# A change to a kernel

A Trainium2 kernel in raw Bass. Each change is traced through the code before it is run; then its result is given, and at the end why.

## The inputs

From the reference program:

~~~python
D_MODEL = 1024
BATCH = 1
SEQ = 1024
DEPTH = 1
CHUNK = 64
Q_BLOCK = 128
MIX_WIDTH = D_MODEL
MLA_HEADS = 4
QK_NOPE_DIM = 128
QK_ROPE_DIM = 64
V_HEAD_DIM = 128
Q_LORA_RANK = 256
KV_LORA_RANK = 128
MLA_WIDTH = MLA_HEADS * V_HEAD_DIM
POOL_WIDTH = MIX_WIDTH - MLA_WIDTH
POOL_WINDOWS = (2, 4, 8, 16)
POOL_GROUPS = len(POOL_WINDOWS)
POOL_GROUP_DIM = POOL_WIDTH // POOL_GROUPS
IN_COLS = Q_LORA_RANK + KV_LORA_RANK + QK_ROPE_DIM + POOL_WIDTH
D_FF = ((8 * D_MODEL + 3 * 256 - 1) // (3 * 256)) * 256
ROPE_THETA = 10000.0
EPS = 1e-6
SM_SCALE = (QK_NOPE_DIM + QK_ROPE_DIM) ** -0.5
N_MOD = 6
kernel_name = "hybrid_mla_pool_adaln_block"
_drawn_inputs = setup_inputs
def setup_inputs(seed: int = 0) -> dict:
    key = jax.random.key(seed)
    ks = jax.random.split(key, 24)
    f32 = jnp.float32
    nrm = lambda k, shape, s: jax.random.normal(k, shape, f32) * s
    gain = lambda k, shape: 1.0 + 0.05 * jax.random.normal(k, shape, f32)
    x = jax.random.normal(ks[0], (BATCH, SEQ, D_MODEL), f32)
    c = jax.random.normal(ks[1], (BATCH, D_MODEL), f32)
    offset = jax.random.randint(ks[2], (BATCH, 1), 0, 8192, dtype=jnp.int32)
    positions = offset + jnp.arange(SEQ, dtype=jnp.int32)[None, :]
    return {
        "x": x,
        "c": c,
        "positions": positions,
        "w_ada": nrm(ks[3], (DEPTH, D_MODEL, N_MOD * D_MODEL), 0.5 * D_MODEL ** -0.5),
        "b_ada": nrm(ks[4], (DEPTH, N_MOD * D_MODEL), 0.02),
        "g_mix": gain(ks[5], (DEPTH, D_MODEL)),
        "w_in": nrm(ks[6], (DEPTH, D_MODEL, IN_COLS), D_MODEL ** -0.5),
        "g_q": gain(ks[7], (DEPTH, Q_LORA_RANK)),
        "g_kv": gain(ks[8], (DEPTH, KV_LORA_RANK)),
        "w_uq": nrm(ks[9], (DEPTH, Q_LORA_RANK, MLA_HEADS, QK_NOPE_DIM + QK_ROPE_DIM), Q_LORA_RANK ** -0.5),
        "w_uk": nrm(ks[10], (DEPTH, KV_LORA_RANK, MLA_HEADS, QK_NOPE_DIM), KV_LORA_RANK ** -0.5),
        "w_uv": nrm(ks[11], (DEPTH, KV_LORA_RANK, MLA_HEADS, V_HEAD_DIM), KV_LORA_RANK ** -0.5),
        "w_pool": nrm(ks[12], (DEPTH, POOL_GROUPS, POOL_GROUP_DIM, POOL_GROUP_DIM), POOL_GROUP_DIM ** -0.5),
        "pool_scale": gain(ks[13], (DEPTH, POOL_WIDTH)),
        "w_o": nrm(ks[14], (DEPTH, MIX_WIDTH, D_MODEL), MIX_WIDTH ** -0.5),
        "g_ffn": gain(ks[15], (DEPTH, D_MODEL)),
        "w_gate": nrm(ks[16], (DEPTH, D_MODEL, D_FF), D_MODEL ** -0.5),
        "w_up": nrm(ks[17], (DEPTH, D_MODEL, D_FF), D_MODEL ** -0.5),
        "w_down": nrm(ks[18], (DEPTH, D_FF, D_MODEL), D_FF ** -0.5),
        "g_final": gain(ks[19], (D_MODEL,)),
    }
def setup_inputs(seed=0):
    import zlib
    import numpy as np
    out = dict(_drawn_inputs(seed))
    spreads = {}
    factors = {'g_mix': 5.294,
     'g_q': 8.0,
     'g_kv': 8.0,
     'w_uk': 2.846,
     'pool_scale': 5.703,
     'g_ffn': 3.862}
    for name, (base, spread) in spreads.items():
        noise = np.random.default_rng([zlib.crc32(name.encode()), seed]).standard_normal(out[name].shape)
        drawn = base * np.exp(spread * noise) if base else spread * noise
        out[name] = __import__('jax').numpy.asarray(drawn.astype(out[name].dtype))
    for name, factor in factors.items():
        out[name] = (out[name] * factor).astype(out[name].dtype)
    return out
~~~

## The kernel

This version passes the check below. Parts that the changes do not touch are left out, as marked.

~~~python
from contextlib import ExitStack
import numpy as np
import concourse.bass as bass
from concourse import mybir
ALU = mybir.AluOpType
ACT = mybir.ActivationFunctionType
AX = mybir.AxisListType
F32 = mybir.dt.float32
F32R = mybir.dt.float32r
BF16 = mybir.dt.bfloat16
I32 = mybir.dt.int32
P = 128
SEQ = 1024
D = 1024
KT = D // P
NT = SEQ // P
HALF = 512
HEADS = 4
NOPE = 128
ROPE = 64
RH = ROPE // 2
QR = 256
LAT = 128
VD = 128
TM = QR + LAT + ROPE
TMW = TM + ROPE
CHUNK = 64
GROUPS = 4
PADW = 16
DFF = 2816
FT = DFF // P
NC = FT // 2
EPS = 1e-6
SCALE = float((NOPE + ROPE) ** -0.5)
MASKED = -float(2.0 ** 100)
HI, LO = 0, 1
PASSES = ((HI, LO), (HI, HI), (LO, HI))
RSQRT_MAGIC = float(0x5F3759DF)
ROUND_MAGIC = float(3 * 2 ** 22)
N_ROWS = 48 + 8 + 8 + 4
ROW_MIX, ROW_FFN, ROW_POOL = 48, 56, 64
KB = 1024
def two_pi_parts():
    rest, parts = 2 * np.pi, []
    for _ in range(4):
        e = int(np.floor(np.log2(rest))) - 6
        part = float(np.floor(rest / 2.0 ** e) * 2.0 ** e)
        parts.append(part)
        rest -= part
    return parts + [float(np.float32(rest))]
def hybrid_block(nc, x, c, positions, w_ada, b_ada, g_mix, w_in, g_q, g_kv, w_uq, w_uk, w_uv,
# ... lines 52 to 55 left out
    nc.alloc_sbuf_tensor("arena", [P, (229344 - base) // 4], F32)
    def at(name, kb, shape, dt=F32):
        return nc.alloc_sbuf_tensor_at(name, shape, dt, offset=base + int(kb * KB))
    def sem(name):
        return enter(nc.semaphore(name))
    X = at("X", 0, [P, NT, D])
    PT = at("PT", 0, [P, 2, NT, HEADS, P], F32R)
    U = at("U", 0, [P, GROUPS, PADW + SEQ])
    UR = at("UR", 0, [P, GROUPS, PADW + SEQ], F32R)
    WIN = at("WIN", 16.25, [P, 2, PADW + SEQ])
    ropeK = at("ropeK", 16.25, [P, 2, NT, 2, RH])
    ropeQ = at("ropeQ", 16.25, [P, 2, HEADS, 2, RH])
    QRD = at("QRD", 18.25, [P, 2, HEADS, 2, ROPE])
    WP = at("WP", 24.5, [P, 2, GROUPS, P], F32R)
    WPraw = at("WPraw", 26.5, [P, GROUPS, P])
    HT = at("HT", 32, [P, 2, KT, SEQ], F32R)
    HTf = at("HTf", 64, [P, KT, SEQ])
    ADA0 = at("ADA0", 32, [P, 4, 4, HALF])
    QRAW = at("QRAW", 32, [P, NT, HEADS, ROPE])
    QN = at("QN", 40, [P, 2, 2, HALF], F32R)
    POOLHI = at("POOLHI", 64, [P, GROUPS, SEQ], F32R)
    QS = at("QS", 64, [P, HEADS, SEQ], F32R)
    WTM = at("WTM", 96, [P, 2, KT, TM], F32R)
    WTMraw = at("WTMraw", 110, [P, KT, TM])
    LT = at("LT", 96, [P, 3, 2, SEQ], F32R)
    PR = at("PR", 96, [P, HEADS, SEQ])
    WUV = at("WUV", 120, [P, 2, HEADS, VD], F32R)
    WUVraw = at("WUVraw", 122, [P, HEADS, VD])
    WU = at("WU", 124, [P, 2, 2, KT, P], F32R)
    WUraw = at("WUraw", 124, [P, 2, 2, KT, P])
    ADAS = at("ADAS", 124, [P, 4, 4, HALF])
# ... lines 87 to 89 left out
    WUQ = at("WUQ", 140, [P, 2, 2, HEADS, NOPE + ROPE], F32R)
    WUQraw = at("WUQraw", 146, [P, 2, HEADS, NOPE + ROPE])
    WUK = at("WUK", 152, [P, 2, HEADS, LAT], F32R)
    WUKraw = at("WUKraw", 152, [P, HEADS, NOPE])
    TMO = at("TMO", 156, [P, NT, TMW])
    JUNK = at("JUNK", 188, [P, SEQ])
    ACC = at("ACC", 172, [P, 2, HALF])
    OL = at("OL", 172, [P, 2, HALF], F32R)
    CKV = at("CKV", 176, [P, 2, NT, LAT], F32R)
    KRT = at("KRT", 184, [P, 2, SEQ], F32R)
    COS = at("COS", 192, [P, NT, RH])
    SIN = at("SIN", 193, [P, NT, RH])
    GQ = at("GQ", 194, [P, QR])
    GKV = at("GKV", 195, [P, LAT])
    ROWS = at("ROWS", 195.5, [P, P])
    ANG = at("ANG", 176, [P, NT, RH])
    TURN = at("TURN", 177, [P, NT, RH])
    SHALF = at("SHALF", 178, [P, NT, RH])
    SQUART = at("SQUART", 179, [P, NT, RH])
    SHROW = at("SHROW", 180, [P, 2, HALF])
# ... lines 110 to 120 left out
    MIX = [at("MIX0", 164, [P, HALF]), at("MIX1", 168, [P, HALF])]
    JUNK2 = at("JUNK2", 180, [P, SEQ])
    XN = at("XN", 184, [P, 2, D])
    ADA2 = at("ADA2", 180, [P, 2, 4, HALF])
    ACTS = at("ACTS", 96, [P, 4, 2, SEQ], F32R)
    WGU = at("WGU", 128, [P, 2, 2, 2, KT, P], F32R)
    WGUraw = at("WGUraw", 128, [P, 2, 2, 2, KT, P])
    WD = at("WD", 160, [P, 2, 2, D], F32R)
    WDraw = at("WDraw", 168, [P, 2, D])
    WD2 = at("WD2", 128, [P, 2, 2, D], F32R)
    WD2raw = at("WD2raw", 136, [P, 2, D])
    HID = at("HID", 176, [P, 2, HALF])
    IDENT = at("IDENT", 196, [P, P])
    ONES = at("ONES", 196.5, [P, P])
    MASKQ = at("MASKQ", 197, [P, P], BF16)
    MASKK = at("MASKK", 197.25, [P, P], BF16)
    o = 197.5
    def small(name, n, dt=F32):
        nonlocal o
        t = at(name, o, [P, n], dt)
        o += (4 * n + 31) // 32 * 32 / KB
        return t
    COLS = small("COLS", N_ROWS)
    MOD = small("MOD", 32)
    G1 = small("G1", KT)
    G2 = small("G2", KT)
    CT = small("CT", KT)
    CS = small("CS", KT)
    POSI = small("POSI", NT, I32)
    POSF = small("POSF", NT)
    FREQ = small("FREQ", RH)
    INV = small("INV", 16)
    SS = small("SS", 16)
    VAR = small("VAR", 16)
    RS = small("RS", 16)
    RT = small("RT", 16)
    RI = small("RI", 16, I32)
    VHALF = small("VHALF", 1)
    NEGM = small("NEGM", 32)
    SUM = small("SUM", 32)
    RSUM = small("RSUM", 32)
# ... lines 162 to 164 left out
    RS3 = small("RS3", NT)
    assert o <= 199.8
    GT1 = at("GT1", 199.8125, [P, D])
    GT2 = at("GT2", 203.8125, [P, D])
    PS = enter(nc.psum_tensor("PS", [P, 8, HALF], F32))
    names = """c_in rows_in pos_in freq_in gq_in gkv_in gt_in wp_in wuv_in wuq_in wuk_in gfin_in out_done
# ... lines 171 to 173 left out
        wu_hi wu_ready u_done u_out windowed pooled lt_T lt_hi lt_lo pool_hi pool_lo wp_hi wp_ready pm_done pm_y pm_hi pm_lo
        wuq_hi wuq_ready wukT wuk_hi wuk_ready wuv_hi wuv_ready
        qr_done qr_raw qr_rot qr_dup qr_T qr_hi qr_lo qn_done qn_hi qn_lo ql_done ql_hi ql_lo
        s_done negmax exp_done rsum p_norm p_T pt_hi pt_lo pv_done ol_hi ol_lo op_done y_hi y_lo
        wo_hi wo_ready mix_done mix_gated x_new ss2 rs2 xn2 t2 ev2 h2_hi h2_ready
        wgu_hi wgu_ready wd_fold wd_hi wd_ready gu_half silu hid act_hi act_ready
        d_bank d_free ss3 rs3 fin""".split()
    S = {n: sem(n) for n in names}
    x_in = [sem(f"x_in{t}") for t in range(NT)]
    sc1_in = [sem(f"sc1_in{i}") for i in range(4)]
    sh1_in = [sem(f"sh1_in{i}") for i in range(4)]
    ada_in = [sem(f"ada_in{i}") for i in range(2)]
    wtm_in = [sem(f"wtm_in{i}") for i in range(4)]
# ... lines 187 to 191 left out
    out_d = out.rearrange("b (t p) d -> (b t) p d", p=P)
# ... lines 193 to 199 left out
    DVE_CHUNKS = (2, 3, 4, 5, 6, 7, 8, 9, 10, 11)
    N_PIECES = 2 * len(DVE_CHUNKS)
    def ada_piece(j):
        if j < 4:
            return ADA0[:, j], sc1_in[j], 16
        ring = ADA1 if j < 8 else ADA2
        return ring[:, j % 2], ada_in[j % 2], 16 * ((j - 4) // 2 + 1)
    def ada_source(ch, kh):
        return ada_d[:, 4 * kh:4 * kh + 4, ch * HALF:(ch + 1) * HALF]
    def flat(ap):
        return ap.rearrange("p a b -> p (a b)")
    def tok(t):
        return slice(t * P, (t + 1) * P)
    def half(i):
        return slice(i * HALF, (i + 1) * HALF)
    BLOCKS = list(range(NT - 1, -1, -1))
    UNITS = [(n_, h, j0) for n_ in range(NT) for h in range(HEADS) for j0 in range(0, BLOCKS[n_] + 1, 4)]
    def units(n_, h):
        return [(q, j0, min(4, BLOCKS[n_] + 1 - j0)) for q, (a, b, j0) in enumerate(UNITS) if (a, b) == (n_, h)]
    def units_done(n_, h):
        return units(n_, h)[-1][0] + 1
    GORDER = list(range(GROUPS - 1, -1, -1))
# ... lines 222 to 224 left out
    def _(sp):
        def load_ada(j):
            buf, s, _ = ada_piece(j)
            if j == 4:
                sp.wait_ge(S["sh1_rows"], 1)
            elif j == 16:
                sp.wait_ge(S["t2"], NT)
            if j >= 4:
                sp.wait_ge(S["acc_done"], j - 1)
            sp.dma_start(buf, ada_source(DVE_CHUNKS[j // 2], j % 2)).then_inc(s, 16)
        sp.dma_start(CT[:], c.rearrange("b (p t) -> p (b t)", t=KT)).then_inc(S["c_in"], 16)
        def load_sh1(j):
            sp.dma_start(ADAS[:, j], ada_source(j // 2, j % 2)).then_inc(sh1_in[j], 16)
        def load_x(t):
            sp.dma_start(X[:, t, :], x_d[t]).then_inc(x_in[t], 16)
# ... lines 240 to 259 left out
        sp.wait_ge(S["gt_zero"], 1)
        sp.dma_start(GT1[0:1, :], b_ada[:, 2 * D:3 * D]).then_inc(S["gt_in"], 16)
        sp.dma_start(GT2[0:1, :], b_ada[:, 5 * D:6 * D]).then_inc(S["gt_in"], 16)
        def load_wu(i):
            g = GORDER[i]
            sp.dma_start(WUraw[:, i % 2, LO], win_d[:, :, TM + g * P:TM + (g + 1) * P]).then_inc(wu_in[i % 2], 16)
# ... lines 266 to 270 left out
        sp.wait_ge(S["t1"], NT)
        sp.dma_start(WPraw[:], w_pool.rearrange("l g c d -> c (l g) d")).then_inc(S["wp_in"], 16)
        load_ada(6)
        load_ada(7)
        sp.wait_ge(S["tm_done"], NT)
        sp.dma_start(WUVraw[:], w_uv.rearrange("l c h v -> c (l h) v")).then_inc(S["wuv_in"], 16)
        sp.wait_ge(S["acc_done"], 8)
        sp.dma_start(WUQraw[:], wuq_d).then_inc(S["wuq_in"], 16)
        sp.dma_start(WUKraw[:], w_uk.rearrange("l c h d -> c (l h) d")).then_inc(S["wuk_in"], 16)
        for i in (2, 3):
            sp.wait_ge(S["u_done"], 2 * (i - 1))
            load_wu(i)
        sp.wait_ge(S["ql_done"], 8)
        for i in range(4):
            sp.dma_start(WO0raw[:, 2 * i:2 * i + 2, :], wo_d[:, 2 * i:2 * i + 2, half(0)]).then_inc(wo_in[i], 16)
        for n_, tiles in ((4, (7, 6, 3, 2)), (NT, (5, 4))):
            sp.wait_ge(S["pv_done"], n_)
            for t in tiles:
# ... lines 289 to 298 left out
        def load_wgu(f, s):
            sp.dma_start(WGUraw[:, s, LO, 0], gate_d[:, :, bass.ds(f * P, P)]).then_inc(wgu_in[s], 16)
            sp.dma_start(WGUraw[:, s, LO, 1], up_d[:, :, bass.ds(f * P, P)]).then_inc(wgu_in[s], 16)
        def load_wd(i, buf=WDraw):
            sp.dma_start(buf[:], down_d[:, bass.ds(2 * i, 2), :]).then_inc(wd_in, 16)
# ... lines 304 to 307 left out
        load_wd(0)
        sp.dma_start(GT1[:], g_final.partition_broadcast(P)).then_inc(S["gfin_in"], 16)
        def chunk_loads(i):
            for s in range(2):
                sp.wait_ge(S["gu_half"], 4 * i + s + 3)
                load_wgu(2 * i + 2 + s, s)
            if not isinstance(i, int) or i > 0:
                sp.wait_ge(S["d_bank"], 16 * i)
                load_wd(i)
        for j in range(16, N_PIECES):
# ... lines 318 to 322 left out
        chunk_loads(NC - 2)
        sp.wait_ge(S["gu_half"], 4 * (NC - 1) + 3)
        sp.wait_ge(S["wd_fold"], NC - 1)
        load_wd(NC - 1, WD2raw)
        for t in range(NT):
            sp.wait_ge(S["fin"], t + 1)
            sp.dma_start(out_d[t], X[:, t, :]).then_inc(S["out_done"], 16)
        sp.wait_ge(S["out_done"], 16 * NT)
    @block.gpsimd
    def _(pool):
        n = 0
        def then(ins):
            nonlocal n
            n += 1
            ins.then_inc(S["pool_step"], 1)
            pool.wait_ge(S["pool_step"], n)
# ... lines 339 to 357 left out
        def wu_hi(g):
            pool.wait_ge(wu_in[g % 2], 16 * (g // 2 + 1))
            pool.tensor_scalar(flat(WU[:, g % 2, HI]), flat(WUraw[:, g % 2, LO]), 1.0, 0.0, ALU.mult, ALU.add).then_inc(S["wu_hi"], 1)
# ... lines 361 to 370 left out
        both = TMO[:, :, QR + LAT:TMW].rearrange("p t (c a d) -> p t c a d", c=2, a=2)
        def twice(ap):
            return ap.rearrange("p t (o d) -> p t o d", o=1).broadcast_to([P, NT, 2, RH])
# ... lines 374 to 423 left out
        def x_add(m, c_, t):
            pool.wait_ge(S["mix_gated"], m + 1)
            if c_ == 0:
                pool.wait_ge(x_in[t], 32)
            pool.tensor_tensor(X[:, t, half(c_)], X[:, t, half(c_)], MIX[m % 2][:], ALU.add).then_inc(S["x_new"], 1)
        for m, t in enumerate(BLOCKS):
            x_add(m, 0, t)
        def h2_hi(t):
            pool.wait_ge(S["ev2"], t + 1)
            pool.tensor_scalar(HT[:, HI, :, tok(t)], HTf[:, :, tok(t)], 1.0, 0.0, ALU.mult, ALU.add).then_inc(S["h2_hi"], 1)
        def wd_fold(i, buf=WDraw):
            pool.wait_ge(wd_in, 16 * i + 16)
            for r in range(2):
                ins = pool.tensor_tensor(buf[:, r], buf[:, r], GT2[:], ALU.mult)
            ins.then_inc(S["wd_fold"], 1)
# ... lines 439 to 444 left out
        pool.wait_ge(S["gt_ready"], 4)
        wd_fold(0)
        wd_fold(1)
        with pool.Fori(2, NC - 1) as i:
            wd_fold(i)
        wd_fold(NC - 1, WD2raw)
    @block.scalar
    def _(act):
        act.wait_ge(S["c_in"], 16)
        act.activation(CS[:], CT[:], ACT.Silu).then_inc(S["act_silu"], 1)
        act.wait_ge(S["ang_ready"], 1)
        act.activation(SHALF[:], ANG[:], ACT.Sin, scale=0.5)
        act.activation(SQUART[:], ANG[:], ACT.Sin, scale=0.25).then_inc(S["sin_ready"], 1)
        def squares1(t):
            act.wait_ge(x_in[t], 16)
            act.activation(JUNK[:], X[:, t, :], ACT.Square, accum_out=SS[:, t:t + 1]).then_inc(S["ss1"], 1)
            act.wait_ge(S["ss1"], t + 1)
        def modulate1(t):
            act.wait_ge(S["t1"], t + 1)
            act.wait_ge(S["modcols"], 1)
            for k in range(KT):
                last = act.activation(HTf[:, k, tok(t)], PS[:, 2 * (t % 2) + k // 4, (k % 4) * P:(k % 4 + 1) * P],
                                      ACT.Identity, scale=G1[:, k:k + 1], bias=MOD[:, k:k + 1])
            last.then_inc(S["hmod"], 1)
        def tm_out(t):
            act.wait_ge(S["tm_done"], t + 1)
            b = 4 + t % 2
            act.activation(TMO[:, t, 0:TM], PS[:, b, 0:TM], ACT.Copy)
            act.activation(JUNK2[:, 0:QR], PS[:, b, 0:QR], ACT.Square, accum_out=SS[:, t:t + 1])
            act.activation(JUNK2[:, QR:QR + LAT], PS[:, b, QR:QR + LAT], ACT.Square,
                           accum_out=SS[:, 8 + t:9 + t]).then_inc(S["tm_out"], 1)
            act.wait_ge(S["tm_out"], t + 1)
        squares1(0)
        act.wait_ge(S["sh1_rows"], 1)
        act.activation(SHROW[0:1], PS[0:1, 4:6, :], ACT.Copy).then_inc(S["sh1_out"], 1)
        for t in range(1, 4):
            squares1(t)
# ... lines 482 to 489 left out
        def u_out(i):
            g = GORDER[i]
            for hf in range(2):
                act.wait_ge(S["u_done"], 2 * i + hf + 1)
                act.activation(U[:, g, PADW + hf * HALF:PADW + (hf + 1) * HALF], PS[:, hf, :], ACT.Copy).then_inc(S["u_out"], 1)
        def lt_hi(t):
            act.wait_ge(S["lt_T"], t + 1)
            b = 2 + t % 2
            act.activation(LT[:, :, HI, tok(t)], PS[:, b, 0:3 * P].rearrange("p (k n) -> p k n", k=3), ACT.Copy)
            act.activation(KRT[:, HI, tok(t)], PS[:, b, 3 * P:], ACT.Copy).then_inc(S["lt_hi"], 1)
        def pooled_hi(i):
            g = GORDER[i]
            act.wait_ge(S["pooled"], i + 1)
            act.wait_ge(S["u_done"], 2 * GROUPS)
            act.activation(POOLHI[:, g], U[:, g, PADW:], ACT.Copy).then_inc(S["pool_hi"], 1)
        u_out(0)
        u_out(1)
# ... lines 507 to 519 left out
        def pm_y(m):
            g, hf = GORDER[m // 2], m % 2
            act.wait_ge(S["pm_done"], m + 1)
            act.activation(HTf[:, 4 + g, half(hf)], PS[:, m % 2, :], ACT.Copy,
                           scale=COLS[:, ROW_POOL + g:ROW_POOL + g + 1]).then_inc(S["pm_y"], 1)
        def ql_hi(i):
            hf, h = 1 - i // 4, i % 4
            act.wait_ge(S["ql_done"], i + 1)
            act.activation(QLhi[:, h, half(hf)], PS[:, 6 + i % 2, :], ACT.Copy).then_inc(S["ql_hi"], 1)
        def qr_twice(i):
            act.wait_ge(S["qr_rot"], i + 1)
            act.activation(QRD[:, i % 2, :, 1], QRD[:, i % 2, :, 0], ACT.Copy).then_inc(S["qr_dup"], 1)
# ... lines 532 to 535 left out
        for i, t in enumerate(BLOCKS):
# ... lines 537 to 543 left out
            act.wait_ge(S["pm_y"], 8)
            act.activation(HT[:, HI, 4 + g, half(hf)], HTf[:, 4 + g, half(hf)], ACT.Copy).then_inc(S["pm_hi"], 1)
            act.wait_ge(S["qr_T"], i + 1)
            act.activation(QS[:, :, tok(t)], PS[:, 2 + i % 2, :].rearrange("p (h n) -> p h n", h=HEADS), ACT.Copy).then_inc(S["qr_hi"], 1)
            if i < NT - 2:
                qr_twice(i + 2)
        ql_hi(7)
        def softmax_exp(n_, b, h):
            m = 4 * n_ + h
            act.wait_ge(S["negmax"], m + 1)
            if n_ >= 1:
                act.wait_ge(S["p_T"], units_done(n_ - 1, h))
            sl = 2 * (h % 2)
            act.activation(PR[:, h, 0:(b + 1) * P], flat(PS[:, sl:sl + 2, :])[:, 0:(b + 1) * P], ACT.Exp,
                           scale=SCALE, bias=NEGM[:, m:m + 1], accum_out=SUM[:, m:m + 1]).then_inc(S["exp_done"], 1)
        def normalise(m):
            if m < 0:
                return
            h, b = m % 4, BLOCKS[m // 4]
            act.wait_ge(S["rsum"], m + 1)
            act.activation(PR[:, h, 0:(b + 1) * P], PR[:, h, 0:(b + 1) * P], ACT.Copy, scale=RSUM[:, m:m + 1]).then_inc(S["p_norm"], 1)
        def turned_hi(n_, h):
            for q, j0, nj in units(n_, h):
                act.wait_ge(S["p_T"], q + 1)
                if h == 0 and n_ >= 1:
                    act.wait_ge(S["pv_done"], n_)
                act.activation(PT[:, HI, j0:j0 + nj, h, :],
                               PS[:, 4 + q % 2, 0:nj * P].rearrange("p (j n) -> p j n", j=nj), ACT.Copy).then_inc(S["pt_hi"], 1)
        def latent_hi(n_):
            act.wait_ge(S["pv_done"], n_ + 1)
            if n_ >= 1:
                act.wait_ge(S["op_done"], n_)
            act.activation(OL[:, HI], PS[:, 6, :], ACT.Copy).then_inc(S["ol_hi"], 1)
        def out_hi(n_):
            act.wait_ge(S["op_done"], n_ + 1)
            act.activation(HT[:, HI, 0:HEADS, tok(BLOCKS[n_])], PS[:, 7, :].rearrange("p (h n) -> p h n", h=HEADS),
                           ACT.Copy).then_inc(S["y_hi"], 1)
        for n_ in range(NT):
            for h in range(HEADS + 1):
# ... lines 583 to 598 left out
        for k in WO1_ORDER:
            act.wait_ge(wo_in[k % 4], 48)
            act.activation(WOhi[1][k], WOraw[1][k], ACT.Copy).then_inc(S["wo_hi"], 1)
        def squares2(t):
            act.wait_ge(S["x_new"], NT + t + 1)
            if t == 0:
                act.wait_ge(S["acc_done"], 16)
            act.activation(JUNK2[:], X[:, t, :], ACT.Square, accum_out=SS2[:, t:t + 1]).then_inc(S["ss2"], 1)
            act.wait_ge(S["ss2"], t + 1)
        def modulate2(t):
            act.wait_ge(S["t2"], t + 1)
            act.wait_ge(S["modcols"], 2)
            for k in range(KT):
                bank = 4 + 2 * (t % 2) + k // 4
                last = act.activation(HTf[:, k, tok(t)], PS[:, bank, (k % 4) * P:(k % 4 + 1) * P], ACT.Identity,
                                      scale=G2[:, k:k + 1], bias=MOD[:, 16 + k:17 + k])
            last.then_inc(S["ev2"], 1)
        def wgu_hi(i, s):
            act.wait_ge(wgu_in[s], 32 * i + 32)
            act.activation(WGU[:, s, HI].rearrange("p a k n -> p (a k n)"),
                           WGUraw[:, s, LO].rearrange("p a k n -> p (a k n)"), ACT.Copy).then_inc(S["wgu_hi"], 1)
        def wd_hi(i, rows=WD, raw=WDraw):
            act.wait_ge(S["wd_fold"], i + 1)
            act.activation(flat(rows[:, HI]), flat(raw[:]), ACT.Copy).then_inc(S["wd_hi"], 1)
        for t in range(NT):
            squares2(t)
# ... lines 625 to 630 left out
        def chunk_act(i, par, more=True):
            first = isinstance(i, int) and i == 0
            if not first:
                wgu_hi(i, 1)
            for hf in range(2):
                for s in range(2):
                    m = 4 * i + 2 * hf + s
                    act.wait_ge(S["gu_half"], m + 1)
                    if not isinstance(m, int) or m >= 2:
                        act.wait_ge(S["act_ready"], m - 1)
                    act.activation(HID[:, s], PS[:, 2 * s, :], ACT.Silu).then_inc(S["silu"], 1)
                    act.wait_ge(S["hid"], m + 1)
                    act.activation(ACTS[:, 2 * par + s, HI, half(hf)], HID[:, s], ACT.Copy).then_inc(S["act_hi"], 1)
                    if hf == 1 and s == 0:
                        if not first:
                            wd_hi(i - 1)
            if more:
                wgu_hi(i + 1, 0)
        chunk_act(0, 0)
        with act.Fori(0, (NC - 3) // 2) as j:
            for par in (1, 0):
                chunk_act(2 * j + (1 if par else 2), par)
        chunk_act(NC - 2, (NC - 2) % 2)
        chunk_act(NC - 1, (NC - 1) % 2, more=False)
        wd_hi(NC - 1, WD2, WD2raw)
        for t in range(NT):
            act.wait_ge(S["d_free"], 4 + 16 * (NC - 1) + 2 * t + 2)
            act.activation(JUNK2[:], X[:, t, :], ACT.Square, accum_out=SS3[:, t:t + 1]).then_inc(S["ss3"], 1)
            act.wait_ge(S["ss3"], t + 1)
    @block.vector
    def _(dve):
        n = 0
        def then(ins):
            nonlocal n
            n += 1
            ins.then_inc(S["dve_step"], 1)
            dve.wait_ge(S["dve_step"], n)
        def inverse_root(res, ss, cols, width, done):
            v, r, rt, ri = VAR[:, 0:cols], RS[:, 0:cols], RT[:, 0:cols], RI[:, 0:cols]
            if res is not None:
                r = res
            then(dve.tensor_scalar(v, ss, 1.0 / width, EPS, ALU.mult, ALU.add))
            if cols == 1:
                dve.tensor_scalar(VHALF[:], v, -0.5, None, ALU.mult)
            then(dve.tensor_scalar(ri, v.bitcast(I32), 1, None, ALU.logical_shift_right))
            then(dve.tensor_scalar(r.bitcast(I32), ri, -1.0, RSQRT_MAGIC, ALU.mult, ALU.add))
            for step in range(3):
                if cols == 1:
                    then(dve.tensor_scalar(rt, r, r, VHALF[:], ALU.mult, ALU.mult))
                else:
                    then(dve.tensor_tensor(rt, r, r, ALU.mult))
                    then(dve.scalar_tensor_tensor(rt, rt, -0.5, v, ALU.mult, ALU.mult))
                ins = dve.scalar_tensor_tensor(r, rt, 1.5, r, ALU.add, ALU.mult)
                if step < 2:
                    then(ins)
            ins.then_inc(done, 1)
        def accumulate(j):
            buf, s, v = ada_piece(j)
            o_, kh = divmod(j, 2)
            ch = DVE_CHUNKS[o_]
            dve.wait_ge(s, v)
            gate_sum = ch in (4, 5, 10, 11)
            if gate_sum:
                dve.wait_ge(S["gt_in"], 32)
                acc = (GT1 if ch < 6 else GT2)[:, half(ch % 2)]
            else:
                acc = ACC[:, ch % 2]
                if kh == 0 and o_ >= 2:
                    dve.wait_ge(S["colsum"], o_ - 1)
            for t in range(4):
                cs = CS[:, 4 * kh + t:4 * kh + t + 1]
                if not gate_sum and kh == 0 and t == 0:
                    ins = dve.tensor_scalar(acc, buf[:, t, :], cs, None, ALU.mult)
                else:
                    ins = dve.scalar_tensor_tensor(acc, buf[:, t, :], cs, acc, ALU.mult, ALU.add)
                if t < 3:
                    then(ins)
            ins.then_inc(S["acc_done"], 1)
            dve.wait_ge(S["acc_done"], j + 1)
        def xn1(t):
            dve.tensor_scalar(X[:, t, :], X[:, t, :], RS[:, t:t + 1], None, ALU.mult).then_inc(S["xn1"], 1)
        def lo(out_, full, hi, ready):
            dve.tensor_tensor(out_, full, hi.bitcast(F32), ALU.subtract).then_inc(ready, 1)
# ... lines 714 to 732 left out
        def roots1(t0):
            dve.wait_ge(S["ss1"], t0 + 2)
            inverse_root(RS[:, t0:t0 + 2], SS[:, t0:t0 + 2], 2, D, S["rs1"])
            dve.wait_ge(S["rs1"], t0 // 2 + 1)
            xn1(t0)
            xn1(t0 + 1)
        def h_lo(t):
            dve.wait_ge(S["h_hi"], t + 1)
            lo(HT[:, LO, :, tok(t)], HTf[:, :, tok(t)], HT[:, HI, :, tok(t)], S["h_ready"])
# ... lines 742 to 745 left out
        dve.scalar_tensor_tensor(G1[:], MOD[:, 8:16], 1.0, COLS[:, ROW_MIX:ROW_MIX + 8], ALU.add, ALU.mult).then_inc(S["modcols"], 1)
# ... lines 747 to 751 left out
        for t0 in range(0, NT, 2):
# ... lines 753 to 756 left out
        def wu_lo(g):
            dve.wait_ge(S["wu_hi"], g + 1)
            lo(flat(WU[:, g % 2, LO]), flat(WUraw[:, g % 2, LO]), flat(WU[:, g % 2, HI]), S["wu_ready"])
        def gate(n_):
            dve.wait_ge(S["colsum"], (3, 4, 9, 10)[n_])
            gt = GT1 if n_ < 2 else GT2
            dve.tensor_copy(gt[:, half(n_ % 2)], PS[:, 6 + n_ % 2 if n_ < 2 else 4 + n_ % 2, :]).then_inc(S["gt_ready"], 1)
# ... lines 764 to 790 left out
        def lt_lo(t):
            dve.wait_ge(S["lt_hi"], t + 1)
            b = 2 + t % 2
            dve.tensor_tensor(LT[:, :, LO, tok(t)], PS[:, b, 0:3 * P].rearrange("p (k n) -> p k n", k=3),
                              LT[:, :, HI, tok(t)].bitcast(F32), ALU.subtract)
            lo(KRT[:, LO, tok(t)], PS[:, b, 3 * P:], KRT[:, HI, tok(t)], S["lt_lo"])
        def pooled(i):
            g = GORDER[i]
            dve.wait_ge(S["windowed"], i + 1)
            sums = WIN[:, (0, 1, 0, 1)[g], PADW:]
            dve.scalar_tensor_tensor(U[:, g, PADW:], sums, 1.0 / 2 ** (g + 1), U[:, g, PADW:],
                                     ALU.mult, ALU.subtract).then_inc(S["pooled"], 1)
# ... lines 803 to 826 left out
        def pm_lo(m):
            g, hf = GORDER[m // 2], m % 2
            dve.wait_ge(S["pm_hi"], m + 1)
            lo(HT[:, LO, 4 + g, half(hf)], HTf[:, 4 + g, half(hf)], HT[:, HI, 4 + g, half(hf)], S["pm_lo"])
        def ql_lo(i):
            hf, h = 1 - i // 4, i % 4
            dve.wait_ge(S["ql_hi"], i + 1)
            lo(QLlo[:, h, half(hf)], PS[:, 6 + i % 2, :], QLhi[:, h, half(hf)], S["ql_lo"])
# ... lines 835 to 844 left out
        def row_max(n_, h):
            m = 4 * n_ + h
            dve.wait_ge(S["s_done"], m + 1)
            sl = 2 * (h % 2)
            then(dve.tensor_reduce(NEGM[:, m:m + 1], flat(PS[:, sl:sl + 2, :])[:, 0:(BLOCKS[n_] + 1) * P], AX.X, ALU.max))
            dve.tensor_scalar(NEGM[:, m:m + 1], NEGM[:, m:m + 1], -SCALE, None, ALU.mult).then_inc(S["negmax"], 1)
        def inv_sum(m):
            if m < 0:
                return
            dve.wait_ge(S["exp_done"], m + 1)
            dve.reciprocal(RSUM[:, m:m + 1], SUM[:, m:m + 1]).then_inc(S["rsum"], 1)
        def turned_lo(n_, h):
            for q, j0, nj in units(n_, h):
                dve.wait_ge(S["pt_hi"], q + 1)
                dve.tensor_tensor(PT[:, LO, j0:j0 + nj, h, :],
                                  PS[:, 4 + q % 2, 0:nj * P].rearrange("p (j n) -> p j n", j=nj),
                                  PT[:, HI, j0:j0 + nj, h, :].bitcast(F32), ALU.subtract).then_inc(S["pt_lo"], 1)
        def latent_lo(n_):
            dve.wait_ge(S["ol_hi"], n_ + 1)
            lo(OL[:, LO], PS[:, 6, :], OL[:, HI], S["ol_lo"])
        def out_lo(n_):
            dve.wait_ge(S["y_hi"], n_ + 1)
            t = tok(BLOCKS[n_])
            lo(HT[:, LO, 0:HEADS, t], PS[:, 7, :].rearrange("p (h n) -> p h n", h=HEADS), HT[:, HI, 0:HEADS, t], S["y_lo"])
        for n_ in range(NT):
# ... lines 870 to 884 left out
        def wo_lo(j):
            k = WO1_ORDER[j]
            dve.wait_ge(S["wo_hi"], KT + j + 1)
            lo(WOlo[1][k], WOraw[1][k], WOhi[1][k], S["wo_ready"])
        def gated(m, c_):
            dve.wait_ge(S["mix_done"], m + 1)
            if m >= 2:
                dve.wait_ge(S["x_new"], m - 1)
            dve.tensor_tensor(MIX[m % 2][:], PS[:, m % 4, :], GT1[:, half(c_)], ALU.mult).then_inc(S["mix_gated"], 1)
        for m in range(NT):
            gated(m, 0)
# ... lines 896 to 900 left out
            if m >= 2:
                accumulate(6 + m)
        def wgu_lo(i, s):
            dve.wait_ge(S["wgu_hi"], 2 * i + s + 1)
            dve.tensor_tensor(WGU[:, s, LO].rearrange("p a k n -> p (a k n)"),
                              WGUraw[:, s, LO].rearrange("p a k n -> p (a k n)"),
                              WGU[:, s, HI].bitcast(F32).rearrange("p a k n -> p (a k n)"), ALU.subtract).then_inc(S["wgu_ready"], 1)
        def h2_lo(t):
            dve.wait_ge(S["h2_hi"], t + 1)
            lo(HT[:, LO, :, tok(t)], HTf[:, :, tok(t)], HT[:, HI, :, tok(t)], S["h2_ready"])
        def xn2(t):
            dve.wait_ge(S["ss2"], t + 1)
            inverse_root(RS2[:, t:t + 1], SS2[:, t:t + 1], 1, D, S["rs2"])
            dve.wait_ge(S["rs2"], t + 1)
            if t >= 2:
                dve.wait_ge(S["t2"], t - 1)
            dve.tensor_scalar(XN[:, t % 2], X[:, t, :], RS2[:, t:t + 1], None, ALU.mult).then_inc(S["xn2"], 1)
        for t in range(NT):
            gated(NT + t, 1)
            if t < 2:
                accumulate(14 + t)
            if t == 2:
                dve.wait_ge(S["colsum"], 8)
                then(dve.tensor_tensor(MOD[:, 16:32], PS[:, 7, 16:32], COLS[:, 24:40], ALU.add))
                dve.scalar_tensor_tensor(G2[:], MOD[:, 24:32], 1.0, COLS[:, ROW_FFN:ROW_FFN + 8],
                                         ALU.add, ALU.mult).then_inc(S["modcols"], 1)
            if t >= 1:
                xn2(t - 1)
            if t >= 3:
                h2_lo(t - 3)
            if t == 6:
                wgu_lo(0, 0)
        xn2(NT - 1)
        h2_lo(NT - 3)
        wgu_lo(0, 1)
        h2_lo(NT - 2)
        h2_lo(NT - 1)
        def hid(m, r):
            dve.wait_ge(S["silu"], m + 1)
            dve.tensor_tensor(HID[:, r], HID[:, r], PS[:, 2 * r + 1, :], ALU.mult).then_inc(S["hid"], 1)
        def act_lo(m, r, slot, hf):
            dve.wait_ge(S["act_hi"], m + 1)
            lo(ACTS[:, slot, LO, half(hf)], HID[:, r], ACTS[:, slot, HI, half(hf)], S["act_ready"])
        def wd_lo(i, rows=WD, raw=WDraw):
            dve.wait_ge(S["wd_hi"], i + 1)
            lo(flat(rows[:, LO]), flat(raw[:]), flat(rows[:, HI]), S["wd_ready"])
        def add_down(i, wgu_next=False):
            for m in range(2 * NT):
                if m == 3 and wgu_next:
                    wgu_lo(i + 2, 0)
                t, c_ = divmod(m, 2)
                dve.wait_ge(S["d_bank"], 16 * i + m + 1)
                dve.tensor_tensor(X[:, t, half(c_)], PS[:, 4 + m % 4, :], X[:, t, half(c_)], ALU.add).then_inc(S["d_free"], 1)
        def chunk_dve(i, par, more=True):
            first = isinstance(i, int) and i == 0
            if not first:
                wgu_lo(i, 1)
            for hf in range(2):
                for s in range(2):
                    m = 4 * i + 2 * hf + s
                    hid(m, s)
                    act_lo(m, s, 2 * par + s, hf)
                    if hf == 1 and s == 0 and not first:
                        wd_lo(i - 1)
                    if first and m < 2:
                        accumulate(16 + 2 * m)
                        accumulate(17 + 2 * m)
            if first:
                wgu_lo(i + 1, 0)
            else:
                add_down(i - 1, wgu_next=more)
        chunk_dve(0, 0)
        gate(2)
        gate(3)
        dve.sem_inc(S["d_free"], 4)
        with dve.Fori(0, (NC - 3) // 2) as j:
            for par in (1, 0):
                chunk_dve(2 * j + (1 if par else 2), par)
        chunk_dve(NC - 2, (NC - 2) % 2)
        chunk_dve(NC - 1, (NC - 1) % 2, more=False)
        wd_lo(NC - 1, WD2, WD2raw)
        def finish(t0, n_):
            dve.wait_ge(S["ss3"], t0 + n_)
            inverse_root(RS3[:, t0:t0 + n_], SS3[:, t0:t0 + n_], n_, D, S["rs3"])
            dve.wait_ge(S["gfin_in"], 16)
            for t in range(t0, t0 + n_):
                if t == t0:
                    dve.wait_ge(S["rs3"], {0: 1, 2: 2, 4: 3, 6: 4, 7: 5}[t])
                dve.scalar_tensor_tensor(X[:, t, :], X[:, t, :], RS3[:, t:t + 1], GT1[:], ALU.mult, ALU.mult).then_inc(S["fin"], 1)
        for m in range(2 * NT):
            t, c_ = divmod(m, 2)
            dve.wait_ge(S["d_bank"], 16 * (NC - 1) + m + 1)
            dve.tensor_tensor(X[:, t, half(c_)], PS[:, 4 + m % 4, :], X[:, t, half(c_)], ALU.add).then_inc(S["d_free"], 1)
            if m in (5, 9, 13):
                finish((m - 5) // 2, 2)
        finish(6, 1)
        finish(7, 1)
    @block.tensor
    def _(pe):
        def product(ps, terms):
            terms = list(terms)
            for n_, (l, r) in enumerate(terms):
                ins = pe.matmul(ps, l, r, start=(n_ == 0), stop=(n_ == len(terms) - 1))
            return ins
        pe.wait_ge(S["pool_const"], 1)
        def col_sum(o_):
            ch = DVE_CHUNKS[o_]
            pe.wait_ge(S["acc_done"], 2 * o_ + 2)
            if ch in (4, 5, 10, 11):
                gt, bank = (GT1, 6 + ch % 2) if ch < 6 else (GT2, 4 + ch % 2)
                if ch == 4:
                    pe.wait_ge(S["modcols"], 1)
                pe.matmul(PS[:, bank, :], ONES[:], gt[:, half(ch % 2)], start=True, stop=True).then_inc(S["colsum"], 1)
                return
            col = 4 * ch if ch < 4 else 16 + 4 * (ch - 6)
            for j in range(4):
                ins = pe.matmul(PS[:, 7, col + j:col + j + 1], ACC[:, ch % 2, j * P:(j + 1) * P], ONES[:, 0:1], start=True, stop=True)
            ins.then_inc(S["colsum"], 1)
# ... lines 1019 to 1033 left out
        def turn_x1(t):
            pe.wait_ge(S["xn1"], t + 1)
            if t >= 2:
                pe.wait_ge(S["hmod"], t - 1)
            for k in range(KT):
                ins = pe.transpose(PS[:, 2 * (t % 2) + k // 4, (k % 4) * P:(k % 4 + 1) * P], X[:, t, k * P:(k + 1) * P], IDENT[:])
            ins.then_inc(S["t1"], 1)
# ... lines 1041 to 1051 left out
        def pool_group(i):
            pe.wait_ge(S["wu_ready"], i + 1)
            for hf in range(2):
                if i >= 1:
                    pe.wait_ge(S["u_out"], 2 * i - 1 + hf)
                product(PS[:, hf, :], [(WU[:, i % 2, a, k, :], HT[:, b, k, half(hf)]) for k in range(KT) for a, b in PASSES]
                        ).then_inc(S["u_done"], 1)
        def turn_latents(t):
            pe.wait_ge(S["tm_norm"], NT)
            pe.wait_ge(S["kr_ready"], 1)
            if t >= 2:
                pe.wait_ge(S["lt_lo"], t - 1)
            for i, c0 in enumerate((0, P, QR, QR + LAT)):
                ins = pe.transpose(PS[:, 2 + t % 2, i * P:(i + 1) * P], TMO[:, t, c0:c0 + P], IDENT[:])
            ins.then_inc(S["lt_T"], 1)
# ... lines 1067 to 1097 left out
        def q_nope(i):
            hf, h = 1 - i // 4, i % 4
            if i == 0:
                pe.wait_ge(S["wuk_ready"], 1)
            if i >= 2:
                pe.wait_ge(S["qn_lo"], i - 1)
            product(PS[:, 4 + i % 2, :], [(WUQ[:, a, k, h, 0:NOPE], LT[:, k, b, half(hf)]) for k in range(2) for a, b in PASSES]
                    ).then_inc(S["qn_done"], 1)
        def q_latent(i):
            h = i % 4
            if i == 0:
                pe.wait_ge(S["gt_ready"], 2)
            pe.wait_ge(S["qn_lo"], i + 1)
            if i >= 2:
                pe.wait_ge(S["ql_lo"], i - 1)
            product(PS[:, 6 + i % 2, :], [(WUK[:, a, h, :], QN[:, i % 2, b, :]) for a, b in PASSES]).then_inc(S["ql_done"], 1)
        def turn_rope(i):
            pe.wait_ge(S["qr_dup"], i + 1)
            pe.wait_ge(S["qr_raw"], NT)
            if i >= 2:
                pe.wait_ge(S["qr_lo"], i - 1)
            for h in range(HEADS):
                ins = pe.transpose(PS[:, 2 + i % 2, h * P:(h + 1) * P], QRD[:, i % 2, h].rearrange("p a d -> p (a d)"), IDENT[:])
            ins.then_inc(S["qr_T"], 1)
# ... lines 1122 to 1127 left out
        QL = (QLhi, QLlo)
# ... lines 1129 to 1150 left out
        def turn_p(n_, h):
            pe.wait_ge(S["p_norm"], 4 * n_ + h + 1)
            for q, j0, nj in units(n_, h):
                if q >= 2:
                    pe.wait_ge(S["pt_lo"], q - 1)
                for j in range(nj):
                    ins = pe.transpose(PS[:, 4 + q % 2, j * P:(j + 1) * P], PR[:, h, (j0 + j) * P:(j0 + j + 1) * P], IDENT[:])
                ins.then_inc(S["p_T"], 1)
        def values(n_):
            b = BLOCKS[n_]
            pe.wait_ge(S["ckv_ready"], 1)
            pe.wait_ge(S["pt_lo"], units_done(n_, HEADS - 1))
            if n_ >= 1:
                pe.wait_ge(S["ol_lo"], n_)
            product(PS[:, 6, :], [(CKV[:, a_, j, :], PT[:, b_, j].rearrange("p h n -> p (h n)"))
                                  for j in range(b + 1) for a_, b_ in PASSES]).then_inc(S["pv_done"], 1)
        def up_values(n_):
            pe.wait_ge(S["wuv_ready"], 1)
            pe.wait_ge(S["ol_lo"], n_ + 1)
            if n_ >= 1:
                pe.wait_ge(S["y_lo"], n_)
            for h in range(HEADS):
                ins = product(PS[:, 7, h * P:(h + 1) * P], [(WUV[:, a_, h, :], OL[:, b_, h * P:(h + 1) * P]) for a_, b_ in PASSES])
            ins.then_inc(S["op_done"], 1)
        for n_ in range(NT):
# ... lines 1176 to 1185 left out
        def mix(m):
# ... lines 1187 to 1194 left out
                pe.wait_ge(S["mix_gated"], m - 3)
            W = {HI: WOhi[c_], LO: WOlo[c_]}
            product(PS[:, m % 4, :], [(HT[:, a_, k, tok(t)], W[b_][k]) for k in range(KT) for a_, b_ in PASSES]
                    ).then_inc(S["mix_done"], 1)
        def turn_x(t):
            pe.wait_ge(S["xn2"], t + 1)
            if t >= 2:
                pe.wait_ge(S["ev2"], t - 1)
            for k in range(KT):
                ins = pe.transpose(PS[:, 4 + 2 * (t % 2) + k // 4, (k % 4) * P:(k % 4 + 1) * P], XN[:, t % 2, k * P:(k + 1) * P], IDENT[:])
            ins.then_inc(S["t2"], 1)
        mix(0)
        up_values(NT - 2)
# ... lines 1208 to 1210 left out
        for m in range(2, 2 * NT):
            mix(m)
            if m in (5, 7, 8, 10):
                col_sum({5: 4, 7: 5, 8: 6, 10: 7}[m])
            if m >= NT + 2:
                turn_x(m - NT - 2)
        turn_x(NT - 2)
        def gate_up(i, s, hf, first=False):
            if hf == 0:
                pe.wait_ge(S["wgu_ready"], 2 * i + s + 1)
            m = 4 * i + 2 * hf + s
            if not first:
                pe.wait_ge(S["hid"], m - 1)
            for a in range(2):
                ins = product(PS[:, 2 * s + a, :], [(WGU[:, s, w_, a, k, :], HT[:, h_, k, half(hf)])
                                                    for k in range(KT) for w_, h_ in PASSES])
            ins.then_inc(S["gu_half"], 1)
        def down(i, par, rows=WD):
            pe.wait_ge(S["wd_ready"], i + 1)
            pe.wait_ge(S["act_ready"], 4 * i + 4)
            for m in range(2 * NT):
                t, c_ = divmod(m, 2)
                pe.wait_ge(S["d_free"], 16 * i + m + 1)
                product(PS[:, 4 + m % 4, :], [(ACTS[:, 2 * par + s, a_, tok(t)], rows[:, b_, s, half(c_)])
                                              for s in range(2) for a_, b_ in PASSES]).then_inc(S["d_bank"], 1)
        pe.wait_ge(S["h2_ready"], 4)
        for s in range(2):
            pe.wait_ge(S["mix_gated"], 2 * NT - 2 + 2 * s)
            gate_up(0, s, 0, first=True)
            if s == 0:
                turn_x(NT - 1)
        pe.wait_ge(S["h2_ready"], NT)
        for s in range(2):
            gate_up(0, s, 1)
        col_sum(8)
        col_sum(9)
        def chunk_pe(i, par):
            for hf in range(2):
                for s in range(2):
                    gate_up(i, s, hf)
            down(i - 1, 1 - par)
# ... lines 1252 to 1258 left out
_INS = ["x", "c", "positions", "w_ada", "b_ada", "g_mix", "w_in", "g_q", "g_kv", "w_uq", "w_uk", "w_uv",
        "w_pool", "pool_scale", "w_o", "g_ffn", "w_gate", "w_up", "w_down", "g_final"]
def kernel(**inputs):
# ... lines 1262 to 1265 left out
    for name in _INS:
        a = np.ascontiguousarray(inputs[name])
        arrays[f"in_{name}"] = a
        args.append(nc.dram_tensor(f"in_{name}", a.shape, mybir.dt.from_np(a.dtype), kind="ExternalInput").ap())
    f = np.power(10000.0, -np.arange(RH) / RH).astype(np.float32)
    arrays["freqs"] = f
    args.append(nc.dram_tensor("freqs", f.shape, F32, kind="ExternalInput").ap())
    args.append(nc.dram_tensor("out", (1, SEQ, D), F32, kind="ExternalOutput").ap())
# ... lines 1274 to 1277 left out
~~~

## The check

Each version is built for the chip and then run in the instruction-level simulator with its race detector on. The run must end, and the outputs must be finite and agree with the reference within bounds. A version can fail by a data race, a semaphore race, a deadlock, NaN or inf, wrong values, a read of memory that it has not written, or a refusal by the build. The simulator fills memory that was never written with NaN and refuses most reads of bytes that still belong to an earlier tile.

## Change 1, to the kernel above

~~~diff
--- before.py
+++ after.py
@@ -129,6 +129,7 @@
     WDraw = at("WDraw", 168, [P, 2, D])
     WD2 = at("WD2", 128, [P, 2, 2, D], F32R)
     WD2raw = at("WD2raw", 136, [P, 2, D])
+    XG = at("XG", 32, [P, NT, D])
     HID = at("HID", 176, [P, 2, HALF])
     IDENT = at("IDENT", 196, [P, P])
     ONES = at("ONES", 196.5, [P, P])
@@ -177,7 +178,7 @@
         s_done negmax exp_done rsum p_norm p_T pt_hi pt_lo pv_done ol_hi ol_lo op_done y_hi y_lo
         wo_hi wo_ready mix_done mix_gated x_new ss2 rs2 xn2 t2 ev2 h2_hi h2_ready
         wgu_hi wgu_ready wd_fold wd_hi wd_ready gu_half silu hid act_hi act_ready
-        d_bank d_free ss3 rs3 fin""".split()
+        d_bank d_free ss3 rs3 x_gain fin""".split()
     S = {n: sem(n) for n in names}
     x_in = [sem(f"x_in{t}") for t in range(NT)]
     sc1_in = [sem(f"sc1_in{i}") for i in range(4)]
@@ -274,12 +275,13 @@
         load_ada(7)
         sp.wait_ge(S["tm_done"], NT)
         sp.dma_start(WUVraw[:], w_uv.rearrange("l c h v -> c (l h) v")).then_inc(S["wuv_in"], 16)
+        sp.wait_ge(S["u_done"], 2)
+        load_wu(2)
         sp.wait_ge(S["acc_done"], 8)
         sp.dma_start(WUQraw[:], wuq_d).then_inc(S["wuq_in"], 16)
         sp.dma_start(WUKraw[:], w_uk.rearrange("l c h d -> c (l h) d")).then_inc(S["wuk_in"], 16)
-        for i in (2, 3):
-            sp.wait_ge(S["u_done"], 2 * (i - 1))
-            load_wu(i)
+        sp.wait_ge(S["u_done"], 4)
+        load_wu(3)
         sp.wait_ge(S["ql_done"], 8)
         for i in range(4):
             sp.dma_start(WO0raw[:, 2 * i:2 * i + 2, :], wo_d[:, 2 * i:2 * i + 2, half(0)]).then_inc(wo_in[i], 16)
@@ -326,7 +328,7 @@
         load_wd(NC - 1, WD2raw)
         for t in range(NT):
             sp.wait_ge(S["fin"], t + 1)
-            sp.dma_start(out_d[t], X[:, t, :]).then_inc(S["out_done"], 16)
+            sp.dma_start(out_d[t], XG[:, t, :]).then_inc(S["out_done"], 16)
         sp.wait_ge(S["out_done"], 16 * NT)
     @block.gpsimd
     def _(pool):
@@ -448,6 +450,11 @@
         with pool.Fori(2, NC - 1) as i:
             wd_fold(i)
         wd_fold(NC - 1, WD2raw)
+        pool.wait_ge(S["gfin_in"], 16)
+        pool.wait_ge(S["gu_half"], 4 * NC)
+        for t in range(NT):
+            pool.wait_ge(S["d_free"], 4 + 16 * (NC - 1) + 2 * t + 2)
+            pool.tensor_tensor(XG[:, t, :], X[:, t, :], GT1[:], ALU.mult).then_inc(S["x_gain"], 1)
     @block.scalar
     def _(act):
         act.wait_ge(S["c_in"], 16)
@@ -602,7 +609,7 @@
         def squares2(t):
             act.wait_ge(S["x_new"], NT + t + 1)
             if t == 0:
-                act.wait_ge(S["acc_done"], 16)
+                act.wait_ge(S["acc_done"], 15)
             act.activation(JUNK2[:], X[:, t, :], ACT.Square, accum_out=SS2[:, t:t + 1]).then_inc(S["ss2"], 1)
             act.wait_ge(S["ss2"], t + 1)
         def modulate2(t):
@@ -642,9 +649,11 @@
                     act.wait_ge(S["hid"], m + 1)
                     act.activation(ACTS[:, 2 * par + s, HI, half(hf)], HID[:, s], ACT.Copy).then_inc(S["act_hi"], 1)
                     if hf == 1 and s == 0:
-                        if not first:
+                        if first:
+                            wgu_hi(i + 1, 0)
+                        else:
                             wd_hi(i - 1)
-            if more:
+            if more and not first:
                 wgu_hi(i + 1, 0)
         chunk_act(0, 0)
         with act.Fori(0, (NC - 3) // 2) as j:
@@ -653,10 +662,18 @@
         chunk_act(NC - 2, (NC - 2) % 2)
         chunk_act(NC - 1, (NC - 1) % 2, more=False)
         wd_hi(NC - 1, WD2, WD2raw)
+        def scale_out(t):
+            act.wait_ge(S["rs3"], (1, 1, 1, 1, 2, 2, 3, 4)[t])
+            act.wait_ge(S["x_gain"], t + 1)
+            act.activation(XG[:, t, :], XG[:, t, :], ACT.Copy, scale=RS3[:, t:t + 1]).then_inc(S["fin"], 1)
         for t in range(NT):
             act.wait_ge(S["d_free"], 4 + 16 * (NC - 1) + 2 * t + 2)
             act.activation(JUNK2[:], X[:, t, :], ACT.Square, accum_out=SS3[:, t:t + 1]).then_inc(S["ss3"], 1)
             act.wait_ge(S["ss3"], t + 1)
+            if t >= 4:
+                scale_out(t - 4)
+        for t in range(NT - 4, NT):
+            scale_out(t)
     @block.vector
     def _(dve):
         n = 0
@@ -917,8 +934,6 @@
             dve.tensor_scalar(XN[:, t % 2], X[:, t, :], RS2[:, t:t + 1], None, ALU.mult).then_inc(S["xn2"], 1)
         for t in range(NT):
             gated(NT + t, 1)
-            if t < 2:
-                accumulate(14 + t)
             if t == 2:
                 dve.wait_ge(S["colsum"], 8)
                 then(dve.tensor_tensor(MOD[:, 16:32], PS[:, 7, 16:32], COLS[:, 24:40], ALU.add))
@@ -926,6 +941,8 @@
                                          ALU.add, ALU.mult).then_inc(S["modcols"], 1)
             if t >= 1:
                 xn2(t - 1)
+            if t < 2:
+                accumulate(14 + t)
             if t >= 3:
                 h2_lo(t - 3)
             if t == 6:
@@ -948,6 +965,8 @@
             for m in range(2 * NT):
                 if m == 3 and wgu_next:
                     wgu_lo(i + 2, 0)
+                if m == 10 and not wgu_next:
+                    wd_lo(NC - 1, WD2, WD2raw)
                 t, c_ = divmod(m, 2)
                 dve.wait_ge(S["d_bank"], 16 * i + m + 1)
                 dve.tensor_tensor(X[:, t, half(c_)], PS[:, 4 + m % 4, :], X[:, t, half(c_)], ALU.add).then_inc(S["d_free"], 1)
@@ -960,14 +979,15 @@
                     m = 4 * i + 2 * hf + s
                     hid(m, s)
                     act_lo(m, s, 2 * par + s, hf)
-                    if hf == 1 and s == 0 and not first:
-                        wd_lo(i - 1)
+                    if hf == 1 and s == 0:
+                        if first:
+                            wgu_lo(i + 1, 0)
+                        else:
+                            wd_lo(i - 1)
                     if first and m < 2:
                         accumulate(16 + 2 * m)
                         accumulate(17 + 2 * m)
-            if first:
-                wgu_lo(i + 1, 0)
-            else:
+            if not first:
                 add_down(i - 1, wgu_next=more)
         chunk_dve(0, 0)
         gate(2)
@@ -978,23 +998,20 @@
                 chunk_dve(2 * j + (1 if par else 2), par)
         chunk_dve(NC - 2, (NC - 2) % 2)
         chunk_dve(NC - 1, (NC - 1) % 2, more=False)
-        wd_lo(NC - 1, WD2, WD2raw)
-        def finish(t0, n_):
+        def roots3(t0, n_):
             dve.wait_ge(S["ss3"], t0 + n_)
             inverse_root(RS3[:, t0:t0 + n_], SS3[:, t0:t0 + n_], n_, D, S["rs3"])
-            dve.wait_ge(S["gfin_in"], 16)
-            for t in range(t0, t0 + n_):
-                if t == t0:
-                    dve.wait_ge(S["rs3"], {0: 1, 2: 2, 4: 3, 6: 4, 7: 5}[t])
-                dve.scalar_tensor_tensor(X[:, t, :], X[:, t, :], RS3[:, t:t + 1], GT1[:], ALU.mult, ALU.mult).then_inc(S["fin"], 1)
         for m in range(2 * NT):
             t, c_ = divmod(m, 2)
             dve.wait_ge(S["d_bank"], 16 * (NC - 1) + m + 1)
             dve.tensor_tensor(X[:, t, half(c_)], PS[:, 4 + m % 4, :], X[:, t, half(c_)], ALU.add).then_inc(S["d_free"], 1)
-            if m in (5, 9, 13):
-                finish((m - 5) // 2, 2)
-        finish(6, 1)
-        finish(7, 1)
+            if m == 9:
+                roots3(0, 4)
+            elif m == 13:
+                roots3(4, 2)
+            elif m == 14:
+                roots3(6, 1)
+        roots3(7, 1)
     @block.tensor
     def _(pe):
         def product(ps, terms):
@@ -1198,6 +1215,8 @@
                     ).then_inc(S["mix_done"], 1)
         def turn_x(t):
             pe.wait_ge(S["xn2"], t + 1)
+            if t == 1:
+                pe.wait_ge(S["modcols"], 2)
             if t >= 2:
                 pe.wait_ge(S["ev2"], t - 1)
             for k in range(KT):
@@ -1214,7 +1233,6 @@
                 col_sum({5: 4, 7: 5, 8: 6, 10: 7}[m])
             if m >= NT + 2:
                 turn_x(m - NT - 2)
-        turn_x(NT - 2)
         def gate_up(i, s, hf, first=False):
             if hf == 0:
                 pe.wait_ge(S["wgu_ready"], 2 * i + s + 1)
@@ -1238,6 +1256,7 @@
             pe.wait_ge(S["mix_gated"], 2 * NT - 2 + 2 * s)
             gate_up(0, s, 0, first=True)
             if s == 0:
+                turn_x(NT - 2)
                 turn_x(NT - 1)
         pe.wait_ge(S["h2_ready"], NT)
         for s in range(2):
~~~

### Trace

1. The hunks in order.
 - XG, F32 [P,8,1024], is placed at 32 KB. Semaphore x_gain is new.
 - SP issues load_wu(2) before the `acc_done` 8 wait and the WUQ/WUK loads.
 - The output DMA reads XG instead of X.
 - Pool writes XG = X*GT1.
 - squares2(0) waits acc_done 15 instead of 16.
 - ACT and DVE move wgu_hi/wgu_lo(1,0) inside chunk 0.
 - ACT gains scale_out. DVE's finish becomes roots3.
 - accumulate(14+t) moves behind xn2(t-1).
 - wd_lo(NC-1) moves into the last add_down at m == 10.
 - turn_x(1) waits modcols 2. turn_x(6) moves behind gate_up(0,0,0).

2. XG bytes. 8*1024*4 = 32 KB, so XG covers 32..64 KB. X ends at 32 KB and HTf starts at 64 KB. The live tensor underneath is HT's HI half. Does anything still read it? Pool waits `S["gu_half"], 4 * NC` = 44. gate_up gives 4 increments for each of 11 chunks, so 44 means the last HT matmul has completed. down reads ACTS (96..128) and WD. DVE's h2_lo reads of HT HI precede h2_ready NT, which PE waits for before later gate_ups. The overlay is closed by the 44.

3. Pool's operands. X tile t is final when both halves of the last add have landed. d_free is 4 from sem_inc, plus 160 from ten add_downs, plus 2t+2. For t=0 that is 166 and for t=7 it is 180, matching `4 + 16 * (NC - 1) + 2 * t + 2`. GT1 holds g_final after gfin_in 16. All operands are in SBUF, which GPSIMD may use. ACT's Square only reads X at that time, and DVE no longer writes X afterwards.

4. ACT tail. scale_out(t) waits x_gain t+1, then rewrites XG[:, t] in place and increments fin; SP waits fin t+1. Who supplies RS3? roots3 calls are (0,4), (4,2), (6,1), (7,1), each one rs3 increment from inverse_root. The tuple (1,1,1,1,2,2,3,4) matches those columns.

5. Can the tail lock up?
 - DVE at m=9 waits ss3 4, which ACT reaches with tiles 0..3 (m up to 7).
 - ACT at t=4 needs m=9 added, done before roots3, and then scale_out(0) needs rs3 1.
 - At m=13 DVE waits ss3 6: ACT's t=5 square needs m=11, and the scale_out(0) before it needs only rs3 1.
 - At m=14 DVE waits ss3 7: ACT's t=6 needs m=13, and scale_out(1) before it needs rs3 1.
 - After m=15, ss3 8 needs d_free 180, and scale_out(2) and (3) need rs3 1. The last four need 2,2,3,4.
 No cycle appears.

6. The removed finish also held the DVE wait on rs3. Does the next inverse_root touch something the unawaited final instruction uses? That instruction reads rt and r and writes its own RS3 columns. The next call first writes VAR, whose earlier reads were followed by a `then` wait. RT is rewritten only after three `then` waits on later instructions of the VectorE FIFO queue, so the earlier final instruction has finished. VHALF's reads were also awaited. Nobody on DVE reads RS3 now. Closed.

7. Chunk 0 weights. After m=2, ACT runs wgu_hi(1,0), waiting wgu_in[0] 64. SP's chunk_loads(0) loads slot 0 after gu_half 3, which is gate_up(0,0,1), the last reader of slot 0. Can SP be stuck before it? Pieces 16..19 need at most acc_done 18. DVE accumulates 16,17 at m=0 and 18,19 at m=1, all before its wgu_lo at m=2. The SP lines after that loop head are left out. ACT issues the conversion before Silu(3); DVE waits wgu_hi 3 before hid(3). The count is 1,2 for chunk 0, then 3. PE's m=3 needs only hid 2. Chunk 1 still starts with (1,1) as count 4, since `more and not first` avoids a duplicate.

8. wd_lo(10) inside add_down(9). Only chunk NC-1 passes more=False, so the call occurs once, after wd_lo(9). DVE waits wd_hi 11. ACT reaches it after chunk_act(10), whose hid and act_lo partners DVE has already issued. It needs wd_fold 11, then wd_in 176, then SP's gu_half 43 and wd_fold 10. None needs adds 10..15 of chunk 9. WD2 covers 128..144, exactly WGU slot 0; gu_half 43 is m=42, its last reader. down(9) reads WD at 160, untouched. The wait is satisfiable and the aliasing is ordered.

9. acc_done 15. JUNK2 is 180..184. ADA2 slot 0 is 180..188 and slot 1 is 188..196. accumulate(14) reads slot 0 and makes the count 15; accumulate(15) reads slot 1 only. So JUNK2 is safe. Now xn2(0) runs before accumulate(15): XN[0] is 184..188, slot 0 only, already consumed. XN[1] is 188..192 in slot 1, written at t=2 after accumulate(15) has been awaited. Later ADA2 loads at j=16 wait t2 8.

10. Cycle around that order? PE's col_sum(7), after mix(10), waits acc_done 16. DVE at t=1 needs mix 9, then ss2 1, which needs x_new 9 and acc_done 15. accumulate(14) needs colsum 6, given after mix(7). Nothing needs a later PE product. The old wait of 16 would have locked here; 15 does not.

11. Bank 7. turn_x(1) writes banks 6 and 7, while DVE reads PS[:,7,16:32]. That read precedes modcols 2 and xn2(1). turn_x(1) runs after mix(11), behind both waits, so the new wait adds no circularity.

12. turn_x(6) after gate_up(0,0,0). Does that gate_up need anything behind t2 7? It waits h2_ready 4, wgu_ready 1 and mix_gated 14. DVE issues gated(14), h2_lo(3) and wgu_lo(0,0) at t=6, before xn2(6), on which turn_x(6) already depended. So ACT's hidden wgu_hi(0,0) position could not rest on turn_x(6) in the passing version. xn2(7) needs t2 6, from the mix loop. Banks 0,1 and 4,5 are disjoint, with ev2 5 guarding the latter.

13. load_wu(2). It overwrites slot 0 LO (128..132) after u_done 2, when pool_group(0) has completed both halves. WUQ/WUK now wait for that group too. ACT's u_out(0) and u_out(1) come before the LT copies that q_nope needs, so no query product precedes the group on PE. The full Pool, DVE and PE orders there are partly left out. load_wu(3) keeps its u_done 4 wait.

14. Weighing. No printed access is left unordered and no wait count is unreachable. The riskiest new access is Pool's write of XG over HT, closed by `pool.wait_ge(S["gu_half"], 4 * NC)`. Next is xn2(0) ahead of accumulate(15), closed by the disjoint ADA2 slots. Regrouping the final multiplication changes only rounding. The residual risk is in the omitted lines. The forecast is a pass.

Verdict before the run: it passes the check (chance of passing: 89 in 100).

### Result

The version passed the check.

## Why change 1 passed

A near version failed with a data race:

~~~text
PsumBankConflict: PSUM bank conflict (core 0): PE WRITE(PS) and the earlier DVE READ(PS) both use PSUM bank 7, partitions 0-31, and nothing orders them: the earlier instruction is DVE instruction #472 and engine PE is only synchronized with DVE instructions through #471.
Prior Instruction I-2633 : DVE TensorTensor wait:S[colsum]>=8 out=[dt.float32@MOD_138_set+16:[[32, 128], [1, 16]]] in=[dt.float32@PS_set+3600:[[4096, 128], [1, 16]], dt.float32@COLS_137_set+24:[[68, 128], [1, 16]]] op=AluOpType.add  update:S[dve_step]++1
[cut]
~~~

From that version to this one:

~~~diff
--- before.py
+++ after.py
@@ -935,8 +935,4 @@
         for t in range(NT):
             gated(NT + t, 1)
-            if t >= 1:
-                xn2(t - 1)
-            if t < 2:
-                accumulate(14 + t)
             if t == 2:
                 dve.wait_ge(S["colsum"], 8)
@@ -944,4 +940,8 @@
                 dve.scalar_tensor_tensor(G2[:], MOD[:, 24:32], 1.0, COLS[:, ROW_FFN:ROW_FFN + 8],
                                          ALU.add, ALU.mult).then_inc(S["modcols"], 1)
+            if t >= 1:
+                xn2(t - 1)
+            if t < 2:
+                accumulate(14 + t)
             if t >= 3:
                 h2_lo(t - 3)
@@ -1216,4 +1216,6 @@
         def turn_x(t):
             pe.wait_ge(S["xn2"], t + 1)
+            if t == 1:
+                pe.wait_ge(S["modcols"], 2)
             if t >= 2:
                 pe.wait_ge(S["ev2"], t - 1)
~~~

The place that broke in the near version was PSUM bank 7. `turn_x(1)` runs after `mix(11)` and writes banks 4 + 2 + k//4, that is 6 and 7, while DVE takes the column sums from `PS[:, 7, 16:32]`. The rule, stated both by the PSUM page and by the message, is that two engines may not touch one bank and quadrant unordered.

In the near version `xn2(t - 1)` stood above the t == 2 block. `xn2(1)` therefore raised xn2 to 2 before DVE's read was issued, and `turn_x(1)` had no other wait reaching that read. The message names that pair's read: I-2633 reads PS_set+3600, and 7*512 + 16 = 3600. It is DVE #472, and PE was synchronized only through #471.

Here the block comes first. Its read is wrapped in `then(...)`, so it has completed before G2 and `xn2(1)` are issued, and `pe.wait_ge(S["xn2"], t + 1)` already covers it. The added `pe.wait_ge(S["modcols"], 2)` orders the same read directly. Either edit alone appears sufficient from the code; no run of the near version with only one of them is shown. The kernel before the change was protected by the same block-before-`xn2` order.

The new wait adds no cycle: the block needs colsum 8, which `col_sum(7)` gives after `mix(10)`, ahead of `turn_x(1)`.

On a chip. No chip run of this version is shown, and a pass in the simulator leaves that open.

The trace in hindsight. The forecast was right. Step 11 decided it: it found banks 6 and 7, DVE's read of bank 7, and both waits in front of `turn_x(1)`. Steps 7, 12 and 13 lean partly on left-out SP, ACT, Pool, DVE and PE lines; step 12 covers its gap with an argument from the earlier passing order. The pass settles for the simulator the doubts about the XG overlay on HT, the ACT and DVE tail, the early `wd_lo` and the reordered WU loads.

To carry over. When DVE work that signals PE is moved past a PSUM read, check whether the PE write that it releases reuses that read's bank, and that the read is completed before the signal or covered by its own wait.
